# A change to a kernel

A Trainium2 kernel in raw Bass. Each change is traced through the code before it is run; then its result is given, and at the end why.

## The inputs

From the reference program:

~~~python
D_MODEL = 1024
BATCH = 1
SEQ = 256
DEPTH = 2
N_HEADS = 8
N_KV_HEADS = 2
HEAD_DIM = 128
Q_GROUP = N_HEADS // N_KV_HEADS
WINDOW = 128
BLOCK = 128
ROPE_THETA = 500000.0
ROPE_DIM = HEAD_DIM // 4
D_RNN = D_MODEL
N_RNN_BLOCKS = 4
RNN_BLOCK_W = D_RNN // N_RNN_BLOCKS
RNN_CONV_W = 4
RG_C = 8.0
D_FF = 3 * D_MODEL
FFN_CONV_W = 3
D_PLE = 256
LN_EPS = 1e-5
DN_ALPHA = (2 * DEPTH) ** 0.25
DN_BETA = (8 * DEPTH) ** -0.25
Q_WIDTH = N_HEADS * HEAD_DIM
KV_WIDTH = N_KV_HEADS * HEAD_DIM
IN_SIZES = (Q_WIDTH, KV_WIDTH, KV_WIDTH, D_RNN, D_RNN, D_MODEL, D_MODEL)
D_IN = sum(IN_SIZES)
kernel_name = "hybrid_swa_rglru_bidir_encoder"
_drawn_inputs = setup_inputs
def setup_inputs(seed: int = 0) -> dict:
    key = jax.random.key(seed)
    ks = jax.random.split(key, 32)
    f32 = jnp.float32
    L = DEPTH
    def nrm(k, shape, scale):
        return jax.random.normal(k, shape, f32) * scale
    rad = jax.random.uniform(ks[10], (L, 2, D_RNN), f32, 0.9, 0.999)
    return {
        "x": jax.random.normal(ks[0], (BATCH, SEQ, D_MODEL), f32),
        "p": jax.random.normal(ks[1], (DEPTH, BATCH, SEQ, D_PLE), f32),
        "ln_in_g": 1.0 + nrm(ks[2], (D_MODEL,), 0.02),
        "ln_in_b": nrm(ks[3], (D_MODEL,), 0.02),
        "w_in": nrm(ks[4], (L, D_MODEL, D_IN), D_MODEL ** -0.5),
        "attn_sink": nrm(ks[5], (L, N_HEADS), 0.5),
        "rnn_conv_w": nrm(ks[6], (L, 2, RNN_CONV_W, D_RNN), RNN_CONV_W ** -0.5),
        "rnn_conv_b": nrm(ks[7], (L, 2, D_RNN), 0.02),
        "rg_w_a": nrm(ks[8], (L, 2, N_RNN_BLOCKS, RNN_BLOCK_W, RNN_BLOCK_W), RNN_BLOCK_W ** -0.5),
        "rg_b_a": nrm(ks[9], (L, 2, D_RNN), 0.02),
        "rg_w_x": nrm(ks[11], (L, 2, N_RNN_BLOCKS, RNN_BLOCK_W, RNN_BLOCK_W), RNN_BLOCK_W ** -0.5),
        "rg_b_x": nrm(ks[12], (L, 2, D_RNN), 0.02),
        "rg_lambda": jnp.log(rad) - jnp.log1p(-rad),
        "w_proj_attn": nrm(ks[13], (L, Q_WIDTH, D_MODEL), Q_WIDTH ** -0.5),
        "w_proj_rnn": nrm(ks[14], (L, D_RNN, D_MODEL), D_RNN ** -0.5),
        "w_out": nrm(ks[15], (L, D_MODEL, D_MODEL), DN_BETA * D_MODEL ** -0.5),
        "ln1_g": 1.0 + nrm(ks[16], (L, D_MODEL), 0.02),
        "ln1_b": nrm(ks[17], (L, D_MODEL), 0.02),
        "w_up": nrm(ks[18], (L, D_MODEL, 2 * D_FF), D_MODEL ** -0.5),
        "ffn_conv_w": nrm(ks[19], (L, FFN_CONV_W, D_FF), FFN_CONV_W ** -0.5),
        "ffn_conv_b": nrm(ks[20], (L, D_FF), 0.02),
        "w_down": nrm(ks[21], (L, D_FF, D_MODEL), DN_BETA * D_FF ** -0.5),
        "w_ple": nrm(ks[22], (L, D_PLE, D_MODEL), DN_BETA * D_PLE ** -0.5),
        "w_ple_gate": nrm(ks[23], (L, D_MODEL, D_MODEL), D_MODEL ** -0.5),
        "ln2_g": 1.0 + nrm(ks[24], (L, D_MODEL), 0.02),
        "ln2_b": nrm(ks[25], (L, D_MODEL), 0.02),
    }
def setup_inputs(seed=0):
    import zlib
    import numpy as np
    out = dict(_drawn_inputs(seed))
    spreads = {}
    factors = {'ln_in_g': 2.684,
     'attn_sink': 64.0,
     'rnn_conv_b': 5.351,
     'rg_b_a': 41.678,
     'rg_b_x': 31.023,
     'ffn_conv_b': 8.0,
     'ln_in_b': 4.951}
    for name, (base, spread) in spreads.items():
        noise = np.random.default_rng([zlib.crc32(name.encode()), seed]).standard_normal(out[name].shape)
        drawn = base * np.exp(spread * noise) if base else spread * noise
        out[name] = __import__('jax').numpy.asarray(drawn.astype(out[name].dtype))
    for name, factor in factors.items():
        out[name] = (out[name] * factor).astype(out[name].dtype)
    return out
~~~

## The kernel

This version passes the check below. Parts that the changes do not touch are left out, as marked.

~~~python
from contextlib import ExitStack
import numpy as np
import concourse.bass as bass
from concourse import mybir
F32 = mybir.dt.float32
F32R = mybir.dt.float32r
I32 = mybir.dt.int32
ALU = mybir.AluOpType
ACT = mybir.ActivationFunctionType
AX_X = mybir.AxisListType.X
P = 128
DEPTH, SEQ, D = 2, 256, 1024
HEADS, KV_HEADS, HEAD_DIM = 8, 2, 128
GROUP = HEADS // KV_HEADS
# ... lines 15 to 19 left out
TT = SEQ // P
# ... lines 21 to 23 left out
D_FF = 3 * D
FF_TILES = D_FF // P
FF_GROUPS = D_FF // 512
# ... lines 27 to 38 left out
UNITS = {
# ... lines 40 to 57 left out
ITEMS = []
for _name in (["q0", "xr0", "xr1", "q1", "kv", "ga0", "ga1", "gr0", "gr1", "yr0", "yr1", "pa0", "pa1", "pr0", "pr1",
               "wo0", "wo1", "ple", "pg0", "g0", "v0"]
              + [f"{_c}{_j - (_c == 'd')}" for _j in range(1, FF_GROUPS - 1) for _c in "gvd"]
              + [f"g{FF_GROUPS - 1}", f"v{FF_GROUPS - 1}", "pg1", f"d{FF_GROUPS - 2}", f"d{FF_GROUPS - 1}"]):
    ITEMS.append((_name, 0))
    if _name in WITH_BLOCK:
        _i = WITH_BLOCK.index(_name)
        ITEMS.append((f"rg{_i // RNN_BLOCKS}", _i % RNN_BLOCKS))
    if _name != "ple":
        ITEMS.append((_name, 1))
    if _name == "pg0":
        ITEMS.append(("ple", 1))
ITEM = {item: n for n, item in enumerate(ITEMS)}
W_SLOTS = 3
RAW_SLOTS = 3
AHEAD = 2
assert len(ITEMS) % W_SLOTS == 0 and len(ITEMS) % RAW_SLOTS == 0
# ... lines 76 to 87 left out
PRODUCT = {}
AFTER_ITEM = [0] * len(ITEMS)
_c = 0
for _n, (_name, _part) in enumerate(ITEMS):
# ... lines 92 to 97 stand in the diff
        _parts = ["half"] if _part == 0 else [0, 1]
    elif _kind == "feature":
        _parts = [_part]
    elif _kind == "gates":
        _parts = [(_part, g) for g in range(2)]
    else:
        _parts = [(_part, t) for t in range(TT)]
    for _p in _parts:
        _c += 1
        PRODUCT[_name, _p] = _c
        if (_name, _p) == ("pg0", 0):
            for _t in range(TT):
                _c += 1
                PRODUCT["ple", (1, _t)] = _c
    AFTER_ITEM[_n] = _c
    if _name in BY_TILE and _part == 1:
        AFTER_ITEM[_n - 1] = PRODUCT[_name, "half"]
    if (_name, _part) == ("ple", 1):
        AFTER_ITEM[_n] = PRODUCT["ple", (1, TT - 1)]
# ... lines 117 to 120 left out
for _n, (_name, _part) in enumerate(ITEMS):
# ... lines 122 to 124 left out
    if _kind in ("gates", "ple") or _part == 0:
        _open[_name] = _touched.index(min(_touched))
        for _b in range(2):
            _bank = 2 * _open[_name] + _b
            RING[_name, (_part, _b) if _kind in ("gates", "ple") else _b] = (_bank, _uses[_bank])
            _uses[_bank] += 1
    _touched[_open[_name]] = _n
RING_USES = list(_uses)
GROUPS = 2 * RNN_BLOCKS // 2
ROUNDS = KV_HEADS * TT
LN_STEPS = 14
PER = dict(
    split=len(ITEMS), hi_part=len(ITEMS), products=AFTER_ITEM[-1],
    ln_step=2 * TT * LN_STEPS, ln_norm=4 * TT, x_turned=3 * 4, x_hi=3 * 4, x_ready=3 * 4,
    rope_step=6, qk_turned=5, qk_ready=5,
    scores=ROUNDS, soft_step=6 * ROUNDS, exp_done=5 * ROUNDS, probs=ROUNDS, probs_turned=ROUNDS,
    probs_back=ROUNDS, mixed=ROUNDS, attn_hi=ROUNDS, attn_ready=ROUNDS,
# ... lines 142 to 153 stand in the diff
            return ctx.enter_context(nc.sbuf_tensor("sb_" + name, shape, dt))
        def sem(name):
            return ctx.enter_context(nc.semaphore(name))
        w_hi = sb("w_hi", [P, W_SLOTS, 2048], F32R)
        w_lo = sb("w_lo", [P, W_SLOTS, 2048], F32R)
# ... lines 159 to 198 left out
        st = sb("st", [P, TT, 2, 6])
# ... lines 200 to 202 left out
        misc = ctx.enter_context(nc.psum_tensor("misc", [P, 4, 512], F32))
# ... lines 204 to 207 left out
        s_products = sem("products")
        s_ln_step = sem("ln_step")
        s_ln_norm = sem("ln_norm")
# ... lines 211 to 245 left out
        s_gate_base = sem("gate_base")
        s_tap_step = sem("tap_step")
        s_gelu = sem("gelu")
        s_f_hi = sem("f_hi")
        s_f_ready = sem("f_ready")
        s_added = sem("added")
        s_ple_step = sem("ple_step")
# ... lines 253 to 259 left out
        s_out = sem("out_stored")
        def value(name, l, count):
            return l * PER[name] + count + BASE.get(name, 0)
        def made(l, name, part):
            return value("products", l, PRODUCT[name, part])
# ... lines 265 to 268 left out
        def all_emptied(eng, l, keys):
            latest = {}
            for key in keys:
                bank, before = RING[key]
# ... lines 273 to 280 stand in the diff
        @block.sync
        def _(sp):
            def item_source(l, n):
                name, part = ITEMS[n]
                kind, src, first = UNITS[name]
                if kind == "gates":
                    return [a[w][bass.ds(l, 1), first, part].rearrange("a (k p) d -> p (a k) d", p=P)
                            for w in ("rg_w_a", "rg_w_x")]
                view = a[src][bass.ds(l, 1)].rearrange("a (k p) n -> p (a k) n", p=P)
                if kind == "token":
                    return [view[:, 4 * part:4 * part + 4, first:first + 512]]
                if kind == "feature":
                    return [view[:, :, first + 256 * part:first + 256 * part + 256]]
                if kind == "ple":
                    return [view[:, :, 512 * part:512 * part + 512]]
                return [view[:, 4 * first + 2 * part:4 * first + 2 * part + 2, :]]
            def load_item(l, n):
                sp.wait_ge(s_split, value("split", l, n - RAW_SLOTS + 1))
# ... lines 299 to 301 left out
                for i, src in enumerate(parts):
                    dst = raw[:, slot, i * step:(i + 1) * step].rearrange("p (k n) -> p k n", k=src.shape[1])
                    sp.dma_start(dst, src).then_inc(s_raw[slot], 16)
            def load_norm(l, n):
                if n == 0:
                    sp.wait_ge(s_ln_norm, value("ln_norm", l, 0))
                else:
                    sp.wait_ge(s_rnn_ready, value("rnn_ready", l, 2))
                sp.dma_start(lnp[:], a["ln"][bass.ds(2 * l + n, 1)].to_broadcast((P, 2, D))).then_inc(s_lnp, 16)
            sp.dma_start(h[:, 0, :], a["x"][0, 0:P, :]).then_inc(s_h[0], 16)
            with sp.Fori(0, DEPTH) as l:
                load_item(l, 0)
                load_norm(l, 0)
                for n in range(1, W_SLOTS):
                    load_item(l, n)
                sp.wait_ge(s_rnn_ready, value("rnn_ready", l, 0))
                sp.dma_start(rnnp[:], a["rnnp"][bass.ds(l, 1)].rearrange("a p d k c -> p (a d) k c")
                             ).then_inc(s_small, 16)
                sp.dma_start(sink[:], a["attn_sink"][bass.ds(l, 1)].to_broadcast((P, HEADS))).then_inc(s_small, 16)
                sp.wait_ge(s_p_turned, value("p_turned", l, 0))
                sp.dma_start(p_in[:], a["p"][bass.ds(l, 1), 0].rearrange("a (t q) c -> q (a t) c", q=P)
                             ).then_inc(s_p, 16)
                for n in range(W_SLOTS, ITEM["gr0", 0]):
                    load_item(l, n)
                sp.wait_ge(s_f_ready, value("f_ready", l, 0))
                sp.dma_start(ffnp[:], a["ffnp"][bass.ds(l, 1)].rearrange("a p k c -> p (a k) c")
                             ).then_inc(s_ffnp, 16)
                for n in range(ITEM["gr0", 0], ITEM["wo0", 1]):
                    load_item(l, n)
                load_norm(l, 1)
                for n in range(ITEM["wo0", 1], len(ITEMS)):
                    load_item(l, n)
# ... lines 334 to 342 stand in the diff
            nc.gpsimd.memset(masks[:], 0.0).then_inc(s_const, 1)
            pool.wait_ge(s_const, 2)
            nc.gpsimd.affine_select(out=ident[:], in_=ident[:], compare_op=ALU.not_equal, fill=1.0, base=0,
# ... lines 346 to 351 left out
        def _(pe):
            def three(dst, lhs, rhs, first, last):
                nc.tensor.matmul(dst, lhs[0], rhs[0], start=first, stop=False)
                nc.tensor.matmul(dst, lhs[0], rhs[1], start=False, stop=False)
                return nc.tensor.matmul(dst, lhs[1], rhs[0], start=False, stop=last)
            def weights(l, n):
                pe.wait_ge(s_split, value("split", l, n + 1))
                return n % W_SLOTS
            def token_part(l, name, hh, t, left):
# ... lines 361 to 363 left out
                for k in range(4):
                    kk = 4 * hh + k
                    cols = slice(512 * k, 512 * k + 512)
# ... lines 367 to 369 left out
            def token_half(l, name, hh, left):
                tile_0 = token_part(l, name, hh, 0, left)
                if hh == 1:
                    tile_0.then_inc(s_products, 1)
                token_part(l, name, hh, 1, left).then_inc(s_products, 1)
            def feature_half(l, name, hh):
# ... lines 376 to 383 left out
                last.then_inc(s_products, 1)
# ... lines 385 to 390 left out
            def token_unit_by_tile(l, name, left, between=None, after=None):
# ... lines 392 to 394 left out
                token_part(l, name, 1, 0, left).then_inc(s_products, 1)
                if after:
                    after()
                token_part(l, name, 0, 1, left).then_inc(s_products, 1)
                token_part(l, name, 1, 1, left).then_inc(s_products, 1)
            def gates_block(l, i):
# ... lines 401 to 403 left out
                for g in range(2):
                    key = (f"rg{direction}", (b, g))
                    pe.wait_ge(s_emptied[RING[key][0]], free(l, key))
                    for d in range(2):
                        for k in range(2):
                            at = 512 * g + 256 * k + P * d
                            last = three(bank_of(key)[:, SEQ * d:SEQ * (d + 1)],
                                         [w_hi[:, slot, at:at + P], w_lo[:, slot, at:at + P]],
                                         [r_hi[:, 2 * b + k, :], r_lo[:, 2 * b + k, :]], k == 0, k == 1)
                    last.then_inc(s_products, 1)
            def ple_part(l, hh, t):
# ... lines 415 to 417 left out
                for k in range(2):
                    cols = slice(512 * k, 512 * k + 512)
                    last = three(bank_of(key), [r_hi[:, k, t * P:(t + 1) * P], r_lo[:, k, t * P:(t + 1) * P]],
                                 [w_hi[:, slot, cols], w_lo[:, slot, cols]], k == 0, k == 1)
                last.then_inc(s_products, 1)
            def q0_tile_1(l):
                turn_h(l, 0, 1)
                x_ready(l, 4)
            def pg0_tile_1(l):
                turn_h(l, 1, 1)
# ... lines 428 to 436 stand in the diff
                        last = three(misc[:, 2 * t + c, :],
                                     [a_hi[:, kk, t * P:(t + 1) * P], a_lo[:, kk, t * P:(t + 1) * P]],
                                     [w_hi[:, slot, cols], w_lo[:, slot, cols]],
                                     j == 0 and hh == 0 and k == 0,
                                     j == FF_GROUPS - 1 and hh == 1 and k == 1)
                return last
            def down_unit(l, j):
                for hh in range(2):
                    pe.wait_ge(s_f_ready, value("f_ready", l, 2 * j + hh + 1))
                    tile_0 = down_part(l, j, hh, 0)
                    if hh == 1:
                        tile_0.then_inc(s_products, 1)
                    down_part(l, j, hh, 1).then_inc(s_products, 1)
# ... lines 450 to 459 stand in the diff
                for k in range(4):
                    last = turn(misc[:, 2 * t + c, k * P:(k + 1) * P], src[:, t, (4 * c + k) * P:(4 * c + k + 1) * P])
                last.then_inc(s_x_turned, 1)
            def turn_h(l, norm, t):
                for c in range(2):
                    pe.wait_ge(s_ln_norm, value("ln_norm", l, 2 * (TT * norm + t) + c + 1))
# ... lines 466 to 468 left out
            def turn_qk(l):
                pe.wait_ge(s_rope_step, value("rope_step", l, 6))
                for i in range(QK_HEADS // 2):
                    if i == 4:
                        pe.wait_ge(s_qk_ready, value("qk_ready", l, 1))
                    for j in range(2):
                        for t in range(TT):
                            last = turn(misc[:, i % 4, (2 * j + t) * P:(2 * j + t + 1) * P], qk[:, t, 2 * i + j, :])
                    last.then_inc(s_qk_turned, 1)
            def scores(l, r):
# ... lines 479 to 483 left out
                for i in range(GROUP):
                    last = nc.tensor.matmul(misc[:, i // 2, SEQ * (i % 2):SEQ * (i % 2 + 1)],
# ... lines 486 to 502 left out
            pe.sem_inc(s_products, BASE["products"])
            pe.sem_inc(s_p_turned, BASE["p_turned"])
            pe.wait_ge(s_const, 5)
            with pe.Fori(0, DEPTH) as l:
# ... lines 507 to 559 left out
                token_part(l, "wo0", 0, 1, x).then_inc(s_products, 1)
                x_ready(l, 4 + 4)
                token_half(l, "wo0", 1, x)
                token_unit_by_tile(l, "wo1", x)
# ... lines 564 to 577 left out
        def _(act):
            def split_hi(l, n):
# ... lines 580 to 582 left out
                act.wait_ge(s_products, value("products", l, used))
                size = item_size(n)
                nc.scalar.copy(w_hi[:, n % W_SLOTS, 0:size], raw[:, slot, 0:size]).then_inc(s_hi_part, 1)
            split = [0]
            def split_to(l, name, part):
                while split[0] <= min(ITEM[name, part] + AHEAD, len(ITEMS) - 1):
                    split_hi(l, split[0])
                    split[0] += 1
            def x_parts(l, count, banks, scale):
                for i, (t, c) in enumerate(banks):
                    act.wait_ge(s_x_turned, value("x_turned", l, count + i + 1))
                    nc.scalar.activation(x_hi[:, 4 * c:4 * c + 4, t * P:(t + 1) * P], misc[:, 2 * t + c, :].rearrange("p (k t) -> p k t", k=4), ACT.Copy,
                                         scale=scale).then_inc(s_x_hi, 1)
            def out_of(l, name, part, dst, func, scale=1.0):
                key = (name, part)
                act.wait_ge(s_products, made(l, name, part))
# ... lines 599 to 611 left out
            def conv_hi(l, i):
                direction, b = divmod(i, RNN_BLOCKS)
                act.wait_ge(s_conv_step, value("conv_step", l, 6 * (i + 1)))
                if direction:
                    act.wait_ge(s_products, made(l, "rg0", (b, 1)))
                nc.scalar.activation(r_hi[:, 2 * b:2 * b + 2, :], xc[:, i % 2], ACT.Copy,
                                     scale=1.0).then_inc(s_rin_hi, 1)
            def gate_curves(l, i):
                direction, b = divmod(i, RNN_BLOCKS)
                name = f"rg{direction}"
                if i == 0:
                    act.wait_ge(s_param_step, value("param_step", l, PER["param_step"]))
                act.wait_ge(s_m2_done, value("m2_done", l, max(0, i - 1)))
                act.wait_ge(s_gated, value("gated", l, max(0, i - 1)))
                for g, dst in ((0, ta), (1, tx)):
                    key = (name, (b, g))
                    act.wait_ge(s_products, made(l, name, (b, g)))
# ... lines 629 to 636 left out
                at = 2 * (b % 2)
# ... lines 638 to 650 left out
                nc.scalar.activation(ta[:, i % 2], decay_a[:, at:at + 2, :], ACT.Square).then_inc(s_pair_ready, 1)
# ... lines 652 to 665 left out
            def probs_back(l, r):
                act.wait_ge(s_probs_turned, value("probs_turned", l, r + 1))
                nc.scalar.copy(pT[:, :, :, :].rearrange("p a g t -> p (a g t)"),
                               misc[:, 2:4, :].rearrange("p a n -> p (a n)")).then_inc(s_probs_back, 1)
# ... lines 670 to 674 left out
            def gate_base(l, j, hh):
                if j == 0 and hh == 0:
                    act.wait_ge(s_ffnp, 16 * l + 16)
                act.wait_ge(s_products, made(l, f"g{j}", hh))
                act.wait_ge(s_f_ready, value("f_ready", l, max(0, 2 * (j - 2) + hh + 1)))
# ... lines 680 to 685 left out
            def gelu(l, j, hh):
# ... lines 687 to 689 left out
            def hidden_hi(l, j, hh):
                act.wait_ge(s_emptied[RING[(f"v{j}", hh)][0]], read_out(l, (f"v{j}", hh)))
                if j >= 2 and hh == 0:
                    act.wait_ge(s_products, value("products", l, PRODUCT[f"d{j - 2}", 1]))
                at = 4 * (j % 2) + 2 * hh
                nc.scalar.activation(a_hi[:, at:at + 2, :], tmp[:, hh + 2 * (j % 2)], ACT.Copy,
                                     scale=1.0).then_inc(s_f_hi, 1)
            def qk_copies(l):
                for i in range(5):
                    act.wait_ge(s_qk_turned, value("qk_turned", l, i + 1))
                    nc.scalar.copy(qkT[:, 2 * i:2 * i + 2, :].rearrange("p k s -> p (k s)"),
                                   misc[:, i % 4, :]).then_inc(s_qk_ready, 1)
            def unit_out(l, name):
                for t in range(TT):
# ... lines 704 to 706 left out
                    elif name == "kv":
                        act.wait_ge(s_products, made(l, "kv", t))
# ... lines 709 to 716 left out
            def xr_out(l, unit, hh):
                at = 4 * unit + 2 * hh
                out_of(l, f"xr{unit}", hh, xT[:, at:at + 2, :].rearrange("p k s -> p (k s)"), ACT.Copy)
            def yr_out(l, unit, hh):
                at = 4 * unit + 2 * hh
                out_of(l, f"yr{unit}", hh, yg[:, at:at + 2, :].rearrange("p k s -> p (k s)"), ACT.Gelu_apprx_tanh)
            def pg_out(l, c, t):
                out_of(l, f"pg{c}", t, gr[:, t, 512 * c:512 * c + 512], ACT.Tanh, 0.5)
            act.wait_ge(s_h[0], 16)
            act.dma_start(h[:, 1, :], a["x"][0, P:SEQ, :]).then_inc(s_h[1], 16)
# ... lines 727 to 735 stand in the diff
                unit_out(l, "q0")
                act.wait_ge(s_param_step, value("param_step", l, 1))
                nc.scalar.activation(lam_t[:, 1], lam_t[:, 0], ACT.Exp).then_inc(s_param_exp, 1)
# ... lines 739 to 753 left out
                for i, name in enumerate(WITH_BLOCK[1:], 1):
# ... lines 755 to 772 left out
                    if name == "gr0":
                        act.wait_ge(s_conv_step, value("conv_step", l, PER["conv_step"]))
# ... lines 775 to 802 left out
                x_parts(l, 10, [(1, 0), (1, 1)], 1.0)
# ... lines 804 to 807 left out
                for j in range(FF_GROUPS):
                    for hh in range(2):
                        split_to(l, f"g{j}", hh)
                        gate_base(l, j, hh)
                    for hh in range(2):
                        split_to(l, f"v{j}", hh)
                        gelu(l, j, hh)
                        hidden_hi(l, j, hh)
                    if j == FF_GROUPS - 1:
# ... lines 817 to 822 left out
        def _(dve):
            def split_lo(l, n):
                dve.wait_ge(s_hi_part, value("hi_part", l, n + 1))
                size = item_size(n)
                hi = w_hi[:, n % W_SLOTS, 0:size].bitcast(F32)
                nc.vector.tensor_tensor(w_lo[:, n % W_SLOTS, 0:size], raw[:, n % RAW_SLOTS, 0:size], hi,
                                        ALU.subtract).then_inc(s_split, 1)
            split = [0]
            def split_to(l, name, part):
                while split[0] <= min(ITEM[name, part] + AHEAD, len(ITEMS) - 1):
                    split_lo(l, split[0])
# ... lines 834 to 842 stand in the diff
                nc.vector.bn_aggr(mv[:, t, 0:2], st[:, t]).then_inc(s_ln_step, 1)
                norm_step(l, n, t, 3)
                mean, var = mv[:, t, 0:1], mv[:, t, 1:2]
                var_eps, nhalf, y, u = (mv[:, t, i:i + 1] for i in range(2, 6))
                nc.vector.tensor_scalar(var_eps, var, LN_EPS, None, ALU.add).then_inc(s_ln_step, 1)
                nc.vector.tensor_scalar(nhalf, var, LN_EPS, -0.5, ALU.add, ALU.mult).then_inc(s_ln_step, 1)
                norm_step(l, n, t, 4)
                nc.vector.tensor_scalar(y.bitcast(I32), var_eps.bitcast(I32), -0.5, RSQRT_MAGIC,
                                        ALU.mult, ALU.add).then_inc(s_ln_step, 1)
                for i in range(3):
                    norm_step(l, n, t, 6 + 2 * i)
                    nc.vector.scalar_tensor_tensor(out=u, in0=y, scalar=y, in1=nhalf, op0=ALU.mult,
                                                   op1=ALU.mult).then_inc(s_ln_step, 1)
                    norm_step(l, n, t, 7 + 2 * i)
                    nc.vector.scalar_tensor_tensor(out=y, in0=u, scalar=1.5, in1=y, op0=ALU.add,
                                                   op1=ALU.mult).then_inc(s_ln_step, 1)
                dve.wait_ge(s_lnp, 32 * l + 16 * n + 16)
                for c in range(2):
                    at = slice(512 * c, 512 * c + 512)
                    nc.vector.scalar_tensor_tensor(out=h[:, t, at], in0=h[:, t, at], scalar=mean, in1=lnp[:, 0, at],
                                                   op0=ALU.subtract, op1=ALU.mult).then_inc(s_ln_step, 1)
                for c in range(2):
                    at = slice(512 * c, 512 * c + 512)
                    norm_step(l, n, t, 13 + c)
# ... lines 867 to 878 stand in the diff
                    nc.vector.scalar_tensor_tensor(
                        out=x_lo[:, 4 * c:4 * c + 4, t * P:(t + 1) * P],
                        in0=misc[:, 2 * t + c, :].rearrange("p (k t) -> p k t", k=4), scalar=scale,
                        in1=x_hi[:, 4 * c:4 * c + 4, t * P:(t + 1) * P].bitcast(F32),
                        op0=ALU.mult, op1=ALU.subtract).then_inc(s_x_ready, 1)
            def params(l):
# ... lines 885 to 894 left out
                nc.vector.tensor_scalar(z2, e, 2.0, None, ALU.add).then_inc(s_param_step, 1)
# ... lines 896 to 903 left out
                for i, k in enumerate((13, 11, 9, 7, 5, 3)):
                    dve.wait_ge(s_param_step, value("param_step", l, 7 + i))
                    nc.vector.scalar_tensor_tensor(out=poly, in0=poly, scalar=1.0 / k, in1=z2, op0=ALU.add,
                                                   op1=ALU.mult).then_inc(s_param_step, 1)
                dve.wait_ge(s_param_step, value("param_step", l, 13))
                nc.vector.scalar_tensor_tensor(out=poly, in0=poly, scalar=1.0, in1=z, op0=ALU.add,
                                               op1=ALU.mult).then_inc(s_param_step, 1)
                dve.wait_ge(s_param_step, value("param_step", l, 14))
                nc.vector.scalar_tensor_tensor(out=coef[:, 1], in0=poly, scalar=-8.0, in1=low, op0=ALU.mult,
                                               op1=ALU.add).then_inc(s_param_step, 1)
                dve.wait_ge(s_param_step, value("param_step", l, 15))
                nc.vector.tensor_scalar(coef[:, 0], coef[:, 1], -1.0, None, ALU.mult).then_inc(s_param_step, 1)
            def rotate(l):
# ... lines 917 to 924 left out
                nc.vector.tensor_tensor(x2, rope_t[1][:, 0], rope_t[1][:, 1], ALU.add).then_inc(s_rope_step, 1)
            def softmax_max(l, r):
# ... lines 927 to 931 left out
                nc.vector.tensor_tensor(other, other, mask, ALU.add).then_inc(s_soft_step, 1)
# ... lines 933 to 941 left out
                nc.vector.tensor_tensor(sm[:, 2, :], sm[:, 1, :], sink[:, heads], ALU.add).then_inc(s_soft_step, 1)
            def softmax_norm(l, r):
                dve.wait_ge(s_exp_done, value("exp_done", l, 5 * r + 5))
                nc.vector.tensor_tensor(sm[:, 5, :], sm[:, 3, :], sm[:, 4, :], ALU.add).then_inc(s_soft_step, 1)
# ... lines 946 to 951 left out
            def attn_out(l, r):
                g, b = divmod(r, TT)
                at = (slice(None), slice(GROUP * g, GROUP * (g + 1)), slice(b * P, (b + 1) * P))
# ... lines 955 to 957 left out
            def conv(l, i):
                direction, b = divmod(i, RNN_BLOCKS)
                dve.wait_ge(s_conv_base, value("conv_base", l, i + 1))
                for k in range(1, CONV_W):
                    for j in range(2):
# ... lines 963 to 967 left out
                        nc.vector.scalar_tensor_tensor(
                            out=xc[:, i % 2, j, to], in0=xT[:, ft, frm], scalar=rnnp[:, direction, ft, k:k + 1],
                            in1=xc[:, i % 2, j, to], op0=ALU.mult, op1=ALU.add).then_inc(s_conv_step, 1)
# ... lines 971 to 975 left out
            def gate_input(l, i):
# ... lines 977 to 979 left out
                nc.vector.scalar_tensor_tensor(out=state[:, 2 * b:2 * b + 2, :], in0=tx[:, i % 2], scalar=1.0,
                                               in1=xc[:, i % 2], op0=ALU.add, op1=ALU.mult).then_inc(s_gated, 1)
                at = 2 * (b % 2)
# ... lines 983 to 986 left out
            def scan(l, g):
                direction, c = divmod(g, 2)
                state = (hb if direction else hf)[:, 4 * c:4 * c + 4, :]
                first = SEQ - 1 if direction else 0
                dve.wait_ge(s_root, value("root", l, g + 1))
                nc.vector.memset(root_m[:, :, first:first + 1], 0.5).then_inc(s_rg_step, 1)
                nc.vector.memset(decay_a[:, :, first:first + 1], 0.0).then_inc(s_rg_step, 1)
# ... lines 994 to 1000 left out
                nc.vector.tensor_tensor_scan(flat, decays, flat, 0.0, ALU.mult, ALU.add).then_inc(s_scanned, 1)
            def rnn_out(l, c):
                at = slice(4 * c, 4 * c + 4)
                dve.wait_ge(s_scanned, value("scanned", l, 3 + c))
                nc.vector.tensor_tensor(hf[:, at, :], hf[:, at, :], hb[:, at, :], ALU.add).then_inc(s_rnn_step, 1)
# ... lines 1006 to 1008 left out
                nc.vector.tensor_tensor(hf[:, at, :], hf[:, at, :], yg[:, at, :], ALU.mult).then_inc(s_rnn_step, 1)
            def rnn_lo(l, c):
                at = slice(4 * c, 4 * c + 4)
# ... lines 1012 to 1014 left out
            def gated_projection(l, name, gate, c, t):
                key = (name, t)
                dve.wait_ge(s_products, made(l, name, t))
                at = gate[:, t, 512 * c:512 * c + 512]
                nc.vector.scalar_tensor_tensor(out=at, in0=at, scalar=1.0, in1=bank_of(key), op0=ALU.add,
                                               op1=ALU.mult).then_inc(s_emptied[RING[key][0]], 1)
            def outer_taps(l, j, hh):
                dve.wait_ge(s_gate_base, value("gate_base", l, 2 * j + hh + 1))
                c = tmp[:, hh + 2 * (j % 2)]
                bank = bank_of((f"g{j}", hh))
                for d in range(2):
                    ft = 4 * j + 2 * hh + d
                    nc.vector.scalar_tensor_tensor(
                        out=c[:, d, 1:SEQ], in0=bank[:, SEQ * d:SEQ * (d + 1) - 1], scalar=ffnp[:, ft, 0:1],
                        in1=c[:, d, 1:SEQ], op0=ALU.mult, op1=ALU.add).then_inc(s_tap_step, 1)
                for d in range(2):
                    ft = 4 * j + 2 * hh + d
                    dve.wait_ge(s_tap_step, value("tap_step", l, 4 * j + 2 * hh + d + 1))
                    last = nc.vector.scalar_tensor_tensor(
                        out=c[:, d, 0:SEQ - 1], in0=bank[:, SEQ * d + 1:SEQ * (d + 1)], scalar=ffnp[:, ft, 2:3],
                        in1=c[:, d, 0:SEQ - 1], op0=ALU.mult, op1=ALU.add)
                last.then_inc(s_emptied[RING[f"g{j}", hh][0]], 1)
            def hidden(l, j, hh):
                key = (f"v{j}", hh)
                dve.wait_ge(s_products, made(l, *key))
                dve.wait_ge(s_gelu, value("gelu", l, 2 * j + hh + 1))
# ... lines 1041 to 1043 left out
            def hidden_lo(l, j, hh):
                dve.wait_ge(s_f_hi, value("f_hi", l, 2 * j + hh + 1))
                at = slice(4 * (j % 2) + 2 * hh, 4 * (j % 2) + 2 * hh + 2)
                nc.vector.tensor_tensor(a_lo[:, at, :], tmp[:, hh + 2 * (j % 2)], a_hi[:, at, :].bitcast(F32),
                                        ALU.subtract).then_inc(s_f_ready, 1)
            def out_proj(l, c, t):
                key = (f"wo{c}", t)
                dve.wait_ge(s_products, made(l, *key))
                at = h[:, t, 512 * c:512 * c + 512]
                nc.vector.scalar_tensor_tensor(out=at, in0=at, scalar=ALPHA, in1=bank_of(key), op0=ALU.mult,
                                               op1=ALU.add).then_inc(s_emptied[RING[key][0]], 1)
            for begin, count in ((s_split, BASE["split"]), (s_ln_norm, 1), (s_rnn_ready, 1), (s_f_ready, 1),
                                 (s_gated, 1), (s_m2_done, 1), (s_scanned, 1), *((s, 1) for s in s_emptied)):
                dve.sem_inc(begin, count)
# ... lines 1058 to 1070 stand in the diff
                split_to(l, "q0", 0)
                split_to(l, "q0", 1)
                params(l)
                split_to(l, "xr0", 0)
# ... lines 1075 to 1080 left out
                split_to(l, "rg0", 0)
                gate_input(l, 0)
                split_to(l, "xr1", 1)
                conv(l, 2)
# ... lines 1085 to 1093 stand in the diff
                    if i >= 4:
                        softmax_norm(l, i - 4)
                    if i >= 5:
# ... lines 1097 to 1112 left out
                for c in range(2):
                    split_to(l, f"pa{c}", 1)
                    for t in range(TT):
                        if c == 0 and t == 0:
                            all_emptied(dve, l, [(name, i) for name in ("ga0", "ga1") for i in range(TT)])
                        gated_projection(l, f"pa{c}", ga, c, t)
                for c in range(2):
                    split_to(l, f"pr{c}", 1)
                    for t in range(TT):
                        if c == 0 and t == 0:
                            all_emptied(dve, l, [(name, i) for name in ("gr0", "gr1") for i in range(TT)])
                        gated_projection(l, f"pr{c}", gr, c, t)
                    all_emptied(dve, l, [(f"pr{c}", t) for t in range(TT)])
                    for t in range(TT):
                        at = (slice(None), t, slice(512 * c, 512 * c + 512))
                        nc.vector.tensor_tensor(ga[at], ga[at], gr[at], ALU.add).then_inc(s_merge, 1)
                    if c == 0:
                        split_to(l, "pr1", 0)
                        x_parts(l, 4, [(0, 0), (1, 0)], 0.5)
                dve.wait_ge(s_p_hi, value("p_hi", l, 1))
                nc.vector.tensor_tensor(r_lo[:, 0:2, :].rearrange("p k s -> p (k s)"), misc[:, 1, :],
                                        r_hi[:, 0:2, :].rearrange("p k s -> p (k s)").bitcast(F32),
                                        ALU.subtract).then_inc(s_p_ready, 1)
# ... lines 1136 to 1153 stand in the diff
                x_parts(l, 10, [(1, 0), (1, 1)], 1.0)
                split_to(l, "pg0", 1)
                for j in range(FF_GROUPS):
# ... lines 1157 to 1163 left out
                    if j == FF_GROUPS - 1:
# ... lines 1165 to 1167 left out
                all_emptied(dve, l, [(f"pg{c}", t) for c in range(2) for t in range(TT)]
# ... lines 1169 to 1171 left out
                nc.vector.scalar_tensor_tensor(out=flat, in0=gr.rearrange("p t n -> p (t n)"), scalar=1.0, in1=flat,
                                               op0=ALU.add, op1=ALU.mult).then_inc(s_ple_step, 1)
                dve.wait_ge(s_ple_step, value("ple_step", l, 1))
                nc.vector.scalar_tensor_tensor(out=h_flat, in0=h_flat, scalar=ALPHA, in1=flat, op0=ALU.mult,
# ... lines 1176 to 1182 stand in the diff
    inv = np.float32(ROPE_THETA) ** (-np.arange(0, ROPE_DIM, 2, dtype=np.float32) / np.float32(ROPE_DIM))
    ang = pos[:, None] * inv[None, :].astype(np.float32)
    both = np.stack([np.cos(ang), np.sin(ang)]).astype(np.float32)
# ... lines 1186 to 1188 left out
def kernel(**inputs):
# ... lines 1190 to 1194 left out
    for i in range(DEPTH):
# ... lines 1196 to 1200 left out
    laid["rnnp"] = rnn.reshape(DEPTH, 2, 8, KT, P).transpose(0, 4, 1, 3, 2)
    ffn = np.concatenate([given["ffn_conv_w"], given["ffn_conv_b"][:, None]], axis=1)
    laid["ffnp"] = ffn.reshape(DEPTH, 4, FF_TILES, P).transpose(0, 3, 2, 1)
# ... lines 1204 to 1213 left out
~~~

## The check

Each version is built for the chip and then run in the instruction-level simulator with its race detector on. The run must end, and the outputs must be finite and agree with the reference within bounds. A version can fail by a data race, a semaphore race, a deadlock, NaN or inf, wrong values, a read of memory that it has not written, or a refusal by the build. The simulator fills memory that was never written with NaN and refuses most reads of bytes that still belong to an earlier tile.

## Change 1, to the kernel above

~~~diff
--- before.py
+++ after.py
@@ -92,6 +92,8 @@
     _kind = kind_of(_n)
     if (_name, _part) == ("ple", 1):
         _parts = []
+    elif _name == f"d{FF_GROUPS - 1}":
+        _parts = [] if _part == 0 else [(0, 0), (0, 1), (1, 0), "half", (1, 1)]
     elif _name in BY_TILE:
         _parts = [] if _part == 0 else [0, "half", 1]
     elif _kind in ("token", "down"):
@@ -142,12 +144,12 @@
     param_step=16, param_exp=1, conv_base=8, conv_step=48, rin_hi=8, rin_ready=8,
     decay=16, pair_ready=8, m2_done=8, gated=8, root=GROUPS, rg_step=3 * GROUPS, scanned=GROUPS,
     rnn_step=4, rnn_hi=2, rnn_ready=2, merge=4, p_turned=1, p_hi=1, p_ready=1,
-    gate_base=12, tap_step=24, gelu=12, f_hi=12, f_ready=12, added=TT, ple_step=2,
+    gate_base=12, tap_step=24, gelu=12, f_hi=12, f_ready=12, added=2 * TT, ple_step=2,
 )
 BASE = {name: 1 for name in ["p_turned", "ln_norm", "rnn_ready", "f_ready", "gated", "m2_done", "scanned",
                              "ple_step"]}
 BASE["split"] = RAW_SLOTS
-BASE["products"] = PER["products"] + 1 - min(AFTER_ITEM[-W_SLOTS], PRODUCT[f"d{FF_GROUPS - 1}", 0])
+BASE["products"] = PER["products"] + 1 - min(AFTER_ITEM[-W_SLOTS], PRODUCT[f"d{FF_GROUPS - 1}", (0, 0)])
 def hybrid_encoder(nc, a, out):
     with ExitStack() as ctx:
         def sb(name, shape, dt=F32):
@@ -273,8 +275,6 @@
                 latest[bank] = max(latest.get(bank, 0), before + 1)
             for bank, count in latest.items():
                 eng.wait_ge(s_emptied[bank], l * RING_USES[bank] + count + 1)
-        def ffn_of_last_layer(eng, l, t):
-            eng.wait_ge(s_products, value("products", l, PRODUCT[f"d{FF_GROUPS - 1}", t] - PER["products"]))
         def bank_of(key):
             return ring[:, RING[key][0], :]
         block = ctx.enter_context(nc.Block())
@@ -334,9 +334,11 @@
             sp.wait_ge(s_ln_norm, value("ln_norm", DEPTH, 0))
             sp.dma_start(lnp[:], a["ln"][2 * DEPTH:2 * DEPTH + 1].to_broadcast((P, 2, D))).then_inc(s_lnp, 16)
             for t in range(TT):
-                sp.wait_ge(s_ln_norm, value("ln_norm", DEPTH, 2 * t + 2))
-                sp.dma_start(out[0, t * P:(t + 1) * P, :], h[:, t, :]).then_inc(s_out, 16)
-            sp.wait_ge(s_out, 16 * TT)
+                for c in range(2):
+                    at = slice(512 * c, 512 * c + 512)
+                    sp.wait_ge(s_ln_norm, value("ln_norm", DEPTH, 2 * t + c + 1))
+                    sp.dma_start(out[0, t * P:(t + 1) * P, at], h[:, t, at]).then_inc(s_out, 16)
+            sp.wait_ge(s_out, 2 * 16 * TT)
         @block.gpsimd
         def _(pool):
             nc.gpsimd.memset(ident[:], 0.0).then_inc(s_const, 1)
@@ -428,9 +430,9 @@
                 ple_part(l, 1, 0)
                 ple_part(l, 1, 1)
                 x_ready(l, 8 + 4)
-            def down_part(l, j, hh, t):
+            def down_part(l, j, hh, t, halves=(0, 1)):
                 slot = weights(l, ITEM[f"d{j}", hh])
-                for c in range(2):
+                for c in halves:
                     for k in range(2):
                         cols = slice(1024 * k + 512 * c, 1024 * k + 512 * (c + 1))
                         kk = 4 * (j % 2) + 2 * hh + k
@@ -450,10 +452,12 @@
             def last_down_unit(l):
                 j = FF_GROUPS - 1
                 pe.wait_ge(s_f_ready, value("f_ready", l, 2 * j + 2))
-                down_part(l, j, 0, 0)
-                down_part(l, j, 1, 0).then_inc(s_products, 1)
-                down_part(l, j, 0, 1).then_inc(s_products, 1)
-                down_part(l, j, 1, 1).then_inc(s_products, 1)
+                for t in range(TT):
+                    for c in range(2):
+                        first = down_part(l, j, 0, t, [c])
+                        if (t, c) == (1, 1):
+                            first.then_inc(s_products, 1)
+                        down_part(l, j, 1, t, [c]).then_inc(s_products, 1)
             def turn(dst, src):
                 return nc.tensor.transpose(dst, src, ident[:])
             def turn_rows(src, t, c):
@@ -727,9 +731,9 @@
             act.dma_start(rope[:], a["rope"]).then_inc(s_rope, 16)
             with act.Fori(0, DEPTH) as l:
                 split_hi(l, 0)
+                x_parts(l, 0, [(0, 0), (0, 1)], 1.0)
                 split_hi(l, 1)
                 split[0] = 2
-                x_parts(l, 0, [(0, 0), (0, 1)], 1.0)
                 split_to(l, "q0", 0)
                 x_parts(l, 2, [(1, 0), (1, 1)], 1.0)
                 split_to(l, "q0", 1)
@@ -834,9 +838,8 @@
                     split[0] += 1
             def norm_step(l, n, t, k):
                 dve.wait_ge(s_ln_step, value("ln_step", l, (TT * n + t) * LN_STEPS + k))
-            def norm_stats(l, n, t):
-                for c in range(2):
-                    nc.vector.bn_stats(st[:, t, c, :], h[:, t, 512 * c:512 * c + 512]).then_inc(s_ln_step, 1)
+            def norm_stats(l, n, t, c):
+                nc.vector.bn_stats(st[:, t, c, :], h[:, t, 512 * c:512 * c + 512]).then_inc(s_ln_step, 1)
             def norm_rest(l, n, t):
                 norm_step(l, n, t, 2)
                 nc.vector.memset(mv[:, t, 6:7], 0.0)
@@ -867,12 +870,14 @@
                     nc.vector.scalar_tensor_tensor(out=h[:, t, at], in0=h[:, t, at], scalar=y, in1=lnp[:, 1, at],
                                                    op0=ALU.mult, op1=ALU.add).then_inc(s_ln_norm, 1)
             def add_ffn(l, t):
-                ffn_of_last_layer(dve, l, t)
                 dve.wait_ge(s_ple_step, value("ple_step", l, 0))
                 dve.wait_ge(s_h[t], 16)
-                nc.vector.tensor_tensor(h[:, t, :], h[:, t, :], misc[:, 2 * t:2 * t + 2, :].rearrange(
-                    "p a n -> p (a n)"), ALU.add).then_inc(s_added, 1)
-                dve.wait_ge(s_added, value("added", l, t + 1))
+                for c in range(2):
+                    dve.wait_ge(s_products, value("products", l, PRODUCT[f"d{FF_GROUPS - 1}", (t, c)] - PER["products"]))
+                    at = h[:, t, 512 * c:512 * c + 512]
+                    nc.vector.tensor_tensor(at, at, misc[:, 2 * t + c, :], ALU.add).then_inc(s_added, 1)
+                    dve.wait_ge(s_added, value("added", l, 2 * t + c + 1))
+                    norm_stats(l, 0, t, c)
             def x_parts(l, count, banks, scale):
                 for i, (t, c) in enumerate(banks):
                     dve.wait_ge(s_x_hi, value("x_hi", l, count + i + 1))
@@ -1058,13 +1063,11 @@
             nc.vector.memset(misc[:], 0.0).then_inc(s_ple_step, 1)
             with dve.Fori(0, DEPTH) as l:
                 add_ffn(l, 0)
-                norm_stats(l, 0, 0)
                 norm_rest(l, 0, 0)
                 split_lo(l, 0)
                 x_parts(l, 0, [(0, 0), (0, 1)], 1.0)
                 split_lo(l, 1)
                 add_ffn(l, 1)
-                norm_stats(l, 0, 1)
                 norm_rest(l, 0, 1)
                 x_parts(l, 2, [(1, 0), (1, 1)], 1.0)
                 split[0] = 2
@@ -1085,9 +1088,9 @@
                 for i, name in enumerate(WITH_BLOCK[1:], 1):
                     if name == "ga0":
                         rotate(l)
-                    split_to(l, name, 0)
                     if i >= 4:
                         softmax_max(l, i - 4)
+                    split_to(l, name, 0)
                     if i + 1 < 2 * RNN_BLOCKS:
                         conv_lo(l, i + 1)
                     split_to(l, f"rg{i // RNN_BLOCKS}", i % RNN_BLOCKS)
@@ -1136,18 +1139,20 @@
                 split_to(l, "wo0", 0)
                 x_parts(l, 6, [(0, 1), (1, 1)], 0.5)
                 split_to(l, "wo0", 1)
-                out_proj(l, 0, 0)
-                out_proj(l, 0, 1)
+                for t in range(TT):
+                    out_proj(l, 0, t)
+                    all_emptied(dve, l, [("wo0", t)])
+                    norm_stats(l, 1, t, 0)
                 split_to(l, "wo1", 0)
                 out_proj(l, 1, 0)
-                all_emptied(dve, l, [("wo0", 0), ("wo1", 0)])
-                norm_stats(l, 1, 0)
+                all_emptied(dve, l, [("wo1", 0)])
+                norm_stats(l, 1, 0, 1)
                 norm_rest(l, 1, 0)
                 split_to(l, "wo1", 1)
                 x_parts(l, 8, [(0, 0), (0, 1)], 1.0)
                 out_proj(l, 1, 1)
-                all_emptied(dve, l, [("wo0", 1), ("wo1", 1)])
-                norm_stats(l, 1, 1)
+                all_emptied(dve, l, [("wo1", 1)])
+                norm_stats(l, 1, 1, 1)
                 split_to(l, "ple", 0)
                 norm_rest(l, 1, 1)
                 split_to(l, "pg0", 0)
@@ -1176,7 +1181,6 @@
                                                op1=ALU.add).then_inc(s_ple_step, 1)
             for t in range(TT):
                 add_ffn(DEPTH, t)
-                norm_stats(DEPTH, 0, t)
                 norm_rest(DEPTH, 0, t)
 def rope_tables():
     pos = np.arange(SEQ, dtype=np.float32)
~~~

### Trace

1. The hunks in diff order.
 - Product table: the last down unit gets five parts, keyed (t, c) plus "half".
 - `added` becomes 2*TT.
 - `BASE["products"]` uses key (0, 0).
 - `ffn_of_last_layer` is removed, taking its `s_products` wait with it.
 - SP stores `out` in halves on `s_out`.
 - PE `down_part` takes `halves`, and `last_down_unit` loops over t and c on `misc` banks 2t+c.
 - ACT runs `x_parts` before `split_hi(l, 1)`.
 - DVE `norm_stats` takes c. `add_ffn` works on halves with statistics inside it, on `h`, `st`, `misc`, `s_added`, `s_ln_step`.
 - DVE calls in the loop head and tail drop `norm_stats`.
 - `softmax_max` moves ahead of `split_to(l, name, 0)`.
 - `wo0`/`wo1`: statistics of the c=0 halves move ahead of `wo1`.

2. Product counts. The parts `[(0, 0), (0, 1), (1, 0), "half", (1, 1)]` give +1 to +5. PE's loop gives one increment for (0,0), one for (0,1), one for (1,0), and at (1,1) one after hh=0 and one after hh=1: five in the same order. "half" then means that the last read of the part 0 weights has ended, which is what `AFTER_ITEM[_n - 1] = PRODUCT[_name, "half"]` needs if d5 is in `BY_TILE`, whose definition is left out. The counts agree.

3. Is an old key of d5 still used? `hidden_hi` reads `PRODUCT[f"d{j - 2}", 1]`; j ends at 5, so d3 is the largest, which keeps integer keys. `BASE["products"]` is renamed. In the printed lines nothing else asks for the old key.

4. Initial credit on `s_products`. `add_ffn` at l=0 waits for PRODUCT[d5,(t,c)] − PER + BASE. With BASE = PER + 1 − min(..., PRODUCT[(0,0)]) the wait for (0,0) is at least 1. PE adds BASE before its loop, so the first trip passes for (0,0). For (1,1) the target is PRODUCT − PER + BASE = BASE, since (1,1) is the last product; that is met too. The misc memset is ordered by `dve.wait_ge(s_ple_step, value("ple_step", l, 0))`, which stays.

5. PE accumulation. Bank 2t+c starts with `j == 0 and hh == 0 and k == 0` and ends with d5's hh=1, k=1. The new loop visits both hh for each bank once, so four accumulating steps per bank in d5 as before, and no new start flag. The DVE add for (0,0) reads bank 0 while PE works on bank 1: different banks, and bank 0 has its last write counted by (0,0). This closes.

6. `add_ffn` statistics. For t=0: add c=0, wait `added` 4l+1, `bn_stats` c=0 (ln_step +1), add c=1, wait 4l+2, `bn_stats` c=1 (+2). Then `norm_rest(l, 0, 0)` starts with the wait for +2. For t=1 the base is 14 and the same pattern gives 16. PER["added"]=4 agrees with 2l·2. Every statistic is counted where the following wait expects it.

7. Final stores. Half c of tile t waits for `ln_norm` 2t+c+1; that increment is on the last write of `h[:, t, at]`, one per half in c order. Four stores of 16 give 64 = `2*16*TT`. The halves do not overlap.

8. ACT order. Does `x_parts` before `split_hi(l, 1)` stall a producer? Its wait is `s_x_turned`, which PE raises after `s_ln_norm`; DVE reaches that through `add_ffn(0)` and `norm_rest(l, 0, 0)`, ahead of `split_lo(l, 1)`. DVE's `split_lo(l, 0)` needs only item 0's high part. DVE's own `x_parts` comes next and needs ACT's `x_parts`. No cycle is visible.

9. `softmax_max` ahead of `split_to(l, name, 0)`: its first wait and PE's place for `scores` stand in left-out lines. With AHEAD=2 the earlier `split_to` of the previous rg block already covers two items further. The printed lines show no cycle.

10. The wo hunk and `s_ln_step`. LN_STEPS=14 per tile: two `bn_stats`, one `bn_aggr`, two `tensor_scalar`, one magic step, six Newton steps, two subtract-multiply steps. `norm_step(l, 1, 0, k)` waits for B+k with B = 28 + 56l. The increments in the new program order are:
 - B+1: `norm_stats(l, 1, 0, 0)`
 - B+2: `norm_stats(l, 1, 1, 0)`, tile 1
 - B+3: `norm_stats(l, 1, 0, 1)`
 - B+4: `bn_aggr` of tile 0.
 Does the wait for B+2 still cover both statistics of tile 0? It does not: tile 1's c=0 statistic fills the count. `bn_aggr(mv[:, 0, 0:2], st[:, 0])` can start with `st[:, 0, 1]` still being written, with only the unsignalled `memset(mv[:, t, 6:7])` between.

11. Do later waits recover? `norm_step(l, n, t, 3)` waits for B+3, already met by the tile 0 c=1 `bn_stats`, while `bn_aggr` raises B+4. So `tensor_scalar(var_eps, var, ...)` reads `mv[:, 0, 1:2]` straight after the instruction that writes it, with no wait that covers that write. The same shift runs on: `norm_step` 4 is met by `bn_aggr`, while `var_eps` raises B+5 and `nhalf` B+6, yet the magic step reads `var_eps`. Each Newton wait 6+2i, 7+2i is also one short of the step just issued. At the end, wait 13 is met one increment before the c=0 subtract-multiply has raised B+14; the c=1 instruction stands between it and its reader.

12. Can another wait supply the order? `all_emptied(dve, l, [("wo1", 0)])` stands before the c=1 statistic. `s_lnp` concerns a load. None of them follows `bn_aggr`. The Trainium skill's VectorE page says that the drain between two Vector instructions does not make a same-engine read-after-write safe, and reports a per-partition statistic read stale by the next instruction. So queue order does not close it.

13. Tile 1 of the same norm: by the end of tile 0 the count is B+15; `norm_stats(l, 1, 1, 1)` raises B+16, and `norm_step(l, 1, 1, 2)` waits for B+14+2 = B+16. From there the counts agree again. The damage lies in tile 0 of norm 1, in both layers. Totals per layer are unchanged and the shifted waits are met one increment early, so nothing hangs on `s_ln_step`.

14. Weighing. The product, added and store counts agree, and no starvation shows. The fault certain on every schedule is the shifted `s_ln_step` count in `norm_rest(l, 1, 0)`: unordered reads of `st` and `mv` in layer 0 already. All increments and waits on that semaphore are in one engine's program order, so a semaphore race is not the natural report. The forecast is a data race found by the detector.

Verdict before the run: it fails with a data race (chance of passing: 4 in 100).

### Result

The version failed with a data race.

~~~text
RaceCondition: Single-core race (core 0)
READ(sb_st) without proper synchronization with prior op WRITE(sb_st) which is DVE instruction #272, but this READ is only synchronized with DVE instructions through #271.
Prior Instruction I-6430 : DVE BNStats wait:S[bank_emptied2]>=R[DVE_tmp_6427] out=[dt.float32@sb_st_set+6:[[24, 128], [1, 6]]] in=[dt.float32@sb_h_set+512:[[2048, 128], [1, 512]]]  update:S[ln_step]++1
Current Instruction I-6435 : DVE BNStatsAggregate out=[dt.float32@sb_mv_set:[[16, 128], [1, 2]]] in=[dt.float32@sb_st_set:[[24, 128], [1, 12]]]  update:S[ln_step]++1
~~~

## Trying a fix

Step 10 found it: I-6430 is the `BNStats` at `sb_st_set+6`, DVE #272, and I-6435 is `bn_aggr`, synchronized only through #271. Every `norm_step` of norm 1, tile 0 needs one more count; correcting the helper mends step 11's waits and keeps the early statistics.

~~~diff
--- before.py
+++ after.py
@@ -838,5 +838,6 @@
                     split[0] += 1
             def norm_step(l, n, t, k):
-                dve.wait_ge(s_ln_step, value("ln_step", l, (TT * n + t) * LN_STEPS + k))
+                early = int(n == 1 and t == 0)
+                dve.wait_ge(s_ln_step, value("ln_step", l, (TT * n + t) * LN_STEPS + k + early))
             def norm_stats(l, n, t, c):
                 nc.vector.bn_stats(st[:, t, c, :], h[:, t, 512 * c:512 * c + 512]).then_inc(s_ln_step, 1)
~~~

Tile 0 of norm 1 now waits from B+3 for both statistics, and its last wait, k = 14, asks for B+15, already raised by then. Tile 1 still starts at B+16, so no total changes and no wait asks for a later increment. The remaining risk is a second fault hidden so far, most likely the moved `softmax_max`, whose partner lines on PE are left out. Chance of passing: 84 in 100.

The patched version passed the check.

The pass confirms that one extra count for norm 1, tile 0 suffices, and it shows no second fault; the patched version was not run on a chip. The patch cures the fault: each shifted wait names its intended writer again. It gives up no part of the change, and the early c=0 statistics stay. The forecast's doubt about `softmax_max` rested on left-out lines; the pass settles it in the simulator only.

## Why change 1 failed

Where a wait on a count is all that orders a read after a compute instruction's write, it must reach that instruction's own increment or one on a later compute instruction of the same engine. Before the change, tile 0's two statistics came consecutively, so the second count meant both. A chip would likely be harmed (not run): the Trainium skill's VectorE page measures a `[P,1]` result read stale as the next op's scalar, the form of `scalar=y` after a shifted wait. One intervening op removes that hazard, so the `memset` may shield the reported pair.

The trace in hindsight. The forecast was right, and by the real cause: step 10. Recounted, steps 11 and 13 hold: 12 increments follow the statistics, so tile 0 ends at B+15 and tile 1's first wait, B+16, agrees again.

Step 12 is false in "None of them follows `bn_aggr`": the `s_lnp` wait stands after `bn_aggr` and the Newton steps; it only fails to signal their completion. It also left out that one intervening op removes the measured hazard.

Step 1 leaves out that the `s_products` wait removed with `ffn_of_last_layer` is written again inside `add_ffn`, once per half; step 4 counts it there.

Step 9 rested on left-out lines. The patched version keeps the product, `added`, store, ACT and `softmax_max` changes, so those doubts close in the simulator.

To carry over. When a change reorders increments of one cumulative semaphore, recount for each wait which instruction raises the count it names; an unchanged total per layer does not show that the right writer was awaited.
